# A change to a kernel

A Trainium2 kernel in Tile. Each change is traced through the code before it is run; then its result is given, and at the end why.

## The inputs

From the reference program:

~~~python
D_MODEL = 1024
BATCH = 1
SEQ = 512
DEPTH = 1
GRID_W = 64
CTX_LEN = 256
N_MOD = 9
FFN_DIM = 2816
RMS_EPS = 1e-6
S5_WIDTH = 512
S5_GROUP = 16
S5_GROUPS = S5_WIDTH // S5_GROUP
S5_STATE = 64
RWKV_WIDTH = 512
RWKV_HEAD = 64
RWKV_HEADS = RWKV_WIDTH // RWKV_HEAD
DECAY_LORA = 64
AAA_LORA = 64
GATE_LORA = 128
LN_X_EPS = 64e-5
CONV_K = 3
IN_COLS = S5_WIDTH + 3 * RWKV_WIDTH + 2 * DECAY_LORA + 2 * AAA_LORA + GATE_LORA + 2 * D_MODEL
kernel_name = 'hybrid_s5_rwkv7_macaron_prefix_dit'
_first_inputs = setup_inputs
_narrow_inputs = setup_inputs
~~~

The reference program's inputs, by name, type and shape:

~~~text
x: float32 [1, 512, 1024]
c: float32 [1, 1024]
ctx: float32 [1, 256, 1024]
c_ctx: float32 [1024]
w_mod: float32 [1, 1024, 9216]
b_mod: float32 [1, 9216]
norm_g: float32 [1, 3, 1024]
ffn_w_gate: float32 [1, 2, 1024, 2816]
ffn_w_up: float32 [1, 2, 1024, 2816]
ffn_w_down: float32 [1, 2, 2816, 1024]
w_in: float32 [1, 1024, 4480]
s5_A_re: float32 [1, 2, 32, 64]
s5_A_im: float32 [1, 2, 32, 64]
s5_log_dt: float32 [1, 2, 32]
s5_B_re: float32 [1, 2, 32, 64, 16]
s5_B_im: float32 [1, 2, 32, 64, 16]
s5_C_re: float32 [1, 2, 32, 16, 64]
s5_C_im: float32 [1, 2, 32, 16, 64]
s5_D: float32 [1, 512]
s5_w_glu: float32 [1, 512, 512]
s5_w_proj: float32 [1, 512, 1024]
rwkv_conv: float32 [1, 3, 3, 1536]
rwkv_w0: float32 [1, 2, 512]
rwkv_w2: float32 [1, 2, 64, 512]
rwkv_a0: float32 [1, 2, 512]
rwkv_a2: float32 [1, 2, 64, 512]
rwkv_g2: float32 [1, 128, 512]
rwkv_k_k: float32 [1, 512]
rwkv_k_a: float32 [1, 512]
rwkv_r_k: float32 [1, 8, 64]
rwkv_ln_g: float32 [1, 512]
rwkv_ln_b: float32 [1, 512]
rwkv_w_o: float32 [1, 512, 1024]
w_out: float32 [1, 1024, 1024]
final_g: float32 [1024]
~~~

## The kernel

This version passes the check below. Parts that the changes do not touch are left out, as marked.

~~~python
from contextlib import ExitStack, contextmanager
import numpy as np
import concourse.bass as bass
import concourse.bacc as bacc
from concourse import mybir
from concourse.tile import TileContext
F32 = mybir.dt.float32
F32R = mybir.dt.float32r
AF = mybir.ActivationFunctionType
OP = mybir.AluOpType
PSUM = bass.MemoryType.PSUM
DRAM = bass.MemoryType.DRAM
D, KT = 1024, 8
NX, NCT, NT = 512, 256, 768
FT = 22
G = 4
EPS = 1e-6
KAPPA = float(np.exp(-0.5))
GROUPS = [(g, min(FT, g + G)) for g in range(0, FT, G)]
M_U, M_R, M_K, M_V, M_WD, M_AD, M_GD, M_GA, M_GB = 0, 4, 8, 12, 16, 17, 18, 19, 27
C0X, CC0 = 8, 4
MARGIN = 0
INS0 = 7
INS = 2
MFB = 2
SPD = 0
WOL = 4
S5V = 600
S5Q = 3000
# ... lines 30 to 36 stand in the diff
S5O = 2
QLO = 3500
QHI = 6000
# ... lines 40 to 46 stand in the diff
WOK = 6
class Plan:
    RATE = {"V": (69, 1.04), "A": (75, 0.833), "P": (150, 2.1)}
    LAT = {"V": 130, "A": 145, "P": 90, "T": 197}
    def __init__(self, nc):
        self.nc = nc
        self.free = dict.fromkeys("VAPTSHD", 0.0)
        self.w, self.r, self.ev, self.streams = {}, {}, {}, []
        self.tick, self.work, self.cold = 0, 0.0, False
        self.filler, self.quota, self.recent = None, None, []
        for name, e in (("vector", "V"), ("scalar", "A"), ("gpsimd", "P"), ("tensor", "T"), ("sync", "S")):
            setattr(self, name, PlanEngine(self, getattr(nc, name), e))
    @property
    def t(self):
        return self.free["T"]
    @staticmethod
    def box(x):
        ap = x.ap
        if x.space in (PSUM, DRAM):
            return x.tensor.name, 0, 1, 0, 1
        p = ap[0][0]
        lo, p0 = x.offset % p, x.offset // p
        return x.tensor.name, lo, lo + 1 + sum((n - 1) * abs(d) for d, n in ap[1:]), p0, p0 + ap[0][1]
    @staticmethod
    def over(table, box):
        n, lo, hi, p0, p1 = box
        return [i for i in table.get(n, ()) if i[0] < hi and lo < i[1] and i[2] < p1 and p0 < i[3]]
    @staticmethod
    def put(table, box, t, e):
        n, lo, hi, p0, p1 = box
        table[n] = [i for i in table.get(n, ()) if not (lo <= i[0] and i[1] <= hi and p0 <= i[2] and i[3] <= p1 and
                                                        i[4] <= t)] + [(lo, hi, p0, p1, t, e)]
    def ready(self, x, e=None):
        return max([i[4] + (100 if e == "T" else 0) for i in self.over(self.w, self.box(x)) if e != "T" or i[5] != "T"],
                   default=0.0)
    def unread(self, x):
        return max([i[4] for i in self.over(self.r, self.box(x))], default=0.0)
    def step(self, e, cost, out, ins, work=0.0):
        t = self.free[e]
        for i in ins:
            t = max(t, self.ready(i, e))
        t = max(t, self.unread(out))
        if e == "T":
            while t // 3413 > self.tick:
                self.tick += 1
                self.cold = self.work < 2800
                self.work = 0.0
            self.work += work
            self.recent.append((t, work))
            cost *= 1 + self.cold
        end = t + cost
        self.free[e] = end
        end += self.LAT[e]
        self.put(self.w, self.box(out), end, e)
        for i in ins:
            self.put(self.r, self.box(i), end, e)
    def dma(self, out, src):
        t = max(self.free["S"], self.ready(src), self.unread(out))
        self.free["S"] = t + 50
        t = self.free["H"] = max(t, self.free["H"]) + 460
        t = self.free["D"] = max(t + 650, self.free["D"]) + out.nbytes() / 360.0
        self.put(self.w, self.box(out), t + 950, "D")
        self.put(self.r, self.box(src), t + 1000, "D")
    def add(self, gen, prio):
        self.streams.append([prio, gen, []])
        self.streams.sort(key=lambda s: s[0])
        return gen
    def post(self, name):
        self.ev[name] = self.t
    def when(self, needs):
        t = 0.0
        for n in needs or ():
            if isinstance(n, str):
                if n not in self.ev:
                    return None
            elif isinstance(n, tuple):
                t = max(t, self.free[n[0]] - n[1])
            else:
                w = self.ready(n)
                t = max(t, w + MARGIN if w else 0.0)
        return t
    def run(self, *until):
        while any(s[1] in until for s in self.streams):
            best, nxt, late = None, None, 0.0
# ... lines 131 to 143 left out
            for s in self.streams if best is None else ():
# ... lines 145 to 152 left out
                if nxt is None or r < nxt:
                    nxt = r
            if best is None:
                assert nxt is not None, [s[2] for s in self.streams]
                self.free["T"] = nxt
# ... lines 158 to 202 left out
class PlanPool:
    def __init__(self, plan, pool):
        self.plan, self.pool, self.rings = plan, pool, {}
    def tile(self, shape, dtype, name, tag=None, bufs=1):
        t = self.pool.tile(shape, dtype, name=name, tag=tag or name, bufs=bufs)
        n = t.tensor.name
        ring = self.rings.setdefault(tag or name, [])
        p = self.plan
        if len(ring) >= bufs:
            old = ring.pop(0)
            p.r[n] = [(0, 1 << 30, 0, 128, max(i[4] for i in p.w.pop(old, []) + p.r.pop(old, []) + [(0,) * 5]), "")]
        ring.append(n)
        return t
class Reg:
    def __init__(self, v, n, p0):
        self.v, self.n, self.p0, self.s = v, n, p0, "xc"[v]
        self.nt, self.nch = n // 128, n // 64
        self.half = [slice(i, i + 256) for i in range(0, n, 256)]
        self.names = "kv" if v else "kvr"
        self.cv, self.kn, self.pd, self.cvq, self.n_conv = {}, {}, {}, [], 0
class Kern:
# ... lines 224 to 231 left out
        return self.psp.tile([128, 512], F32, name=f"b{i}")
# ... lines 233 to 238 left out
        self.slots = [s for s in self.slots if s[0] is not pool]
# ... lines 240 to 258 left out
    def w_split(self):
# ... lines 260 to 269 left out
        r, sr = self.raw.pop(i)
        self.slots.remove(s)
        wh, wl = (s[0].tile([128, 8, 128], F32R, name=n, tag=f"{n}{s[1]}") for n in ("wh", "wl"))
        nc.scalar.copy(wh[:, :nb], r[:, :nb])
# ... lines 274 to 276 left out
        if sr[0] not in self.gone:
            self.raws.append(sr)
        self.wsp[i] = (wh, wl, s)
    def dense(self):
        yield ["go"]
        i = 0
        while i < len(self.items):
# ... lines 284 to 290 left out
            for _ in range(la):
# ... lines 292 to 296 left out
            for j in range(i, i + n):
                s = self.wsp.pop(j)[2]
                if s[0] not in self.gone:
                    self.slots.append(s)
# ... lines 301 to 309 left out
    def mm3(self, out, wh, wl, hi, lo, st, sp):
# ... lines 311 to 313 left out
        mm(out, wl, hi, start=False, stop=sp)
    @staticmethod
    def drain(*gens):
        for g in gens:
            for _ in g:
                pass
    def build(self):
        nc, tc, a, es = self.nc, self.tc, self.a, self.es
        self.X, self.C = X, C = Reg(0, NX, 4), Reg(1, NCT, 0)
        self.raw, self.wsp, self.n_load, self.n_split, self.late = {}, {}, 0, 0, None
        self.slots, self.raws, self.gone, self.end, self.items = [], [], set(), {}, []
        per = es.enter_context(self.pool("per"))
        self.W = es.enter_context(self.pool("W"))
        self.psp = es.enter_context(self.pool("psp", space=PSUM))
# ... lines 328 to 358 left out
        self.yd = D_("yd", 4, 128, 8, 64)
# ... lines 360 to 363 left out
        for i, it in enumerate(self.ffn_items(0, X)):
            self.items.append(it)
            if i >= INS0 and (i - INS0) % INS == 0 and win:
                self.items.append(win.pop(0))
# ... lines 368 to 380 left out
        with ExitStack() as pb:
# ... lines 382 to 388 left out
            X.sp = self.s5s.enter_context(self.pool("s5p"))
            X.hs = X.sp.tile([128, 65, 2, 32], F32, name="hs")
# ... lines 391 to 404 left out
    def mods01(self):
# ... lines 406 to 432 left out
        def done(j, u):
            if j == 1:
                self.mod_A(0, ks=slice(2 * u, 2 * u + 2))
            else:
                self.sch.post(f"mod{u}")
        yield from self.mod_run([(j, u) for u in range(4) for j in (1, 0)], self.wm, 4, lambda j: j + 1, loaded, step, done)
    def mod_run(self, todo, pool, bufs, bank, loaded=None, step=None, done=None):
        nc, ws = self.nc, []
        steps = [(j, u, k) for j, u in todo for k in (0, 4)]
        def load(n):
            while len(ws) < min(n, len(steps)):
                j, u, k = steps[len(ws)]
                if loaded:
                    loaded(len(ws))
                ws.append(pool.tile([128, 4, 256], F32, name="wmod", bufs=bufs))
                nc.sync.dma_start(ws[-1], self.a["wmod"][j, :, k:k + 4, u * 256:(u + 1) * 256])
                if loaded and len(ws) == len(steps):
                    loaded(len(ws))
        for n, (j, u, k) in enumerate(steps):
            load(n + bufs)
            if step:
                step(n)
            if k == 0:
                pr = self.bank(bank(j))[:, 0:256]
            yield [ws[n], self.zs]
            for i in range(4):
                nc.tensor.matmul(pr[i * 32:i * 32 + 32], self.zs[:, k + i], ws[n][:, i], start=k == 0, stop=k == 4)
# ... lines 460 to 462 left out
            nc.scalar.copy(row, pr)
# ... lines 464 to 467 left out
            ks = slice(2 * u, 2 * u + 2)
# ... lines 469 to 473 left out
        yield from self.mod_run([(j, u) for j in (5, 6, 7, 8) for u in range(4)], pool, 2, lambda j: 2)
# ... lines 475 to 525 left out
    def mod_A(self, i, variants=(0, 1), ks=slice(0, KT)):
# ... lines 527 to 532 left out
    def rsqrt(self, pool, src, n, scale, eps):
# ... lines 534 to 539 left out
        for _ in range(3):
# ... lines 541 to 566 left out
    def modulated(self, pool, src, pb, i, k, v, hl):
# ... lines 568 to 577 left out
        nc.scalar.copy(hi, h)
# ... lines 579 to 603 left out
    def ffn_items(self, l, r):
# ... lines 605 to 609 left out
        for gi, (g0, g1) in enumerate(GROUPS):
            for i, f in enumerate(range(g0, g1)):
                for s in range(2):
                    j = 2 * f + s
                    if j < lead:
                        out.append((wgu[l, f, s], 8, lambda *ws: self.gu_first(l, r, ws), lead))
                    elif f == FT - 1 and not r.v:
                        out.append((wgu[l, f, s], 8, lambda *ws: self.tail(l, r, ws), 4, [f"fp{l}x2"]))
                    else:
                        out.append((wgu[l, f, s], 8, lambda wh, wl, f=f, s=s: self.gu_mm(l, r, f, s, wh, wl), 1))
# ... lines 620 to 628 left out
        for h in range(2):
            out.append((wdn[l, 2 * h:2 * h + 2, :, p0:p1].rearrange("q p f e m -> p q (f e) m"), 8,
                        lambda *ws: self.down_last(l, r, ws), 2))
        return out
    def gu_first(self, l, r, ws):
        n = len(ws)
        px = [self.dbank()[:, :r.n] for _ in range(n)]
# ... lines 636 to 641 left out
    def tail(self, l, r, ws):
# ... lines 643 to 647 left out
        def half(s, c):
# ... lines 649 to 656 left out
            else:
                nc.vector.tensor_mul(prod[:, c], sil[:, c], px)
                nc.scalar.copy(ah[:, c], prod[:, c])
# ... lines 660 to 673 left out
    def gu_evac(self, l, r, f, s, px):
# ... lines 675 to 678 left out
        else:
# ... lines 680 to 683 left out
            nc.scalar.copy(ah, prod)
# ... lines 685 to 729 left out
        nc, a, sch, X, C = self.nc, self.a, self.sch, self.X, self.C
# ... lines 731 to 761 left out
        yield from self.mod_run([(2, u) for u in range(4)], self.wm, 4, lambda j: 2)
        self.mod_gp(0, 0.5)
        self.sch.post("gp0")
        yield from self.mod_run([(j, u) for j in (3, 4) for u in range(4)], self.wm, 4, lambda j: 2)
# ... lines 766 to 771 left out
    def ctx_run(self, es, wrs):
        X, C, sch = self.X, self.C, self.sch
        yield ["wm", "dl0c0", "hx17"]
        X.fp = es.enter_context(self.pool("fpx"))
# ... lines 776 to 795 left out
        s5s, C.sp = self.right("s5c")
        C.hs = C.sp.tile([128, 32, 2, 32], F32, name="hs")
# ... lines 798 to 806 left out
        X.fp2 = es.enter_context(self.pool("fpx2"))
        X.acc = [[X.fp2.tile([128, 256], F32, name=f"accx{b}{i}") for i in range(2)] for b in range(2)]
# ... lines 809 to 813 left out
    def s5_build(self, sb):
        nc, a = self.nc, self.a
        V, A_, Pg, PE = nc.vector, nc.scalar, nc.gpsimd, nc.tensor
        C = lambda n: sb.tile([128, 32], F32, name=n)
# ... lines 818 to 851 left out
        A_.activation(cs, th, AF.Sin, scale=0.5)
# ... lines 853 to 894 left out
        half = lambda n: sb.tile([128, 2, 256], F32, name=n, bufs=1 + (n == "X"))
# ... lines 896 to 901 left out
        todo = [(d, h2) for d in range(2) for h2 in range(8)]
# ... lines 903 to 906 left out
        def load(n, name, src):
            t = sb.tile([128, 2, 2, 16], F32, name=name, bufs=2)
            d, h2 = todo[n]
            c = slice(d * 16 + h2 * 2, d * 16 + h2 * 2 + 2)
            for i in range(2):
                nc.sync.dma_start(t[:, i], src[i, :, c])
            return t, c
        def outputs():
            nxt = load(0, "hc", a["s5C"])
            for n, (d, h2) in enumerate(todo):
                (Ct, c), nxt = nxt, load(n + 1, "hc", a["s5C"]) if n < 15 else None
                yield [Ct, ("V", S5V)]
                H, ms = half("H"), half("mh")
                ks = slice(1, 9) if d == 0 else slice(8, 0, -1)
                for o, (r0, b0, r1, b1, op) in enumerate(terms):
                    V.tensor_mul(r4(ms[:, 0]), bk(pw, r0, ks, c), bb(Ct[:, b0]))
                    V.tensor_mul(r4(ms[:, 1]), bk(pw, r1, ks, c), bb(Ct[:, b1]))
                    if o == 0:
                        V.tensor_tensor(H[:, 0], ms[:, 0], ms[:, 1], op=OP.subtract)
                    else:
                        V.scalar_tensor_tensor(H[:, 1], ms[:, 0], -1.0, ms[:, 1], op0=OP.mult, op1=OP.subtract)
                    yield [("V", S5V)]
                for r in range(2):
                    nc.sync.dma_start(self.Hd[2 * h2:2 * h2 + 2, :, d, r].rearrange("e p f -> p e f"),
                                      H[:, r].rearrange("p (e f) -> p e f", e=2))
            self.sch.post("s5h")
        self.sch.add(outputs(), S5P)
        nb, nx = load(0, "hb", a["s5B"]), load(0, "hk", a["s5C"])
        for n, (d, h2) in enumerate(todo):
            (B, c), (Ct, c) = nb, nx
            if n < 15:
                nb, nx = load(n + 1, "hb", a["s5B"]), load(n + 1, "hk", a["s5C"])
            yield [B, ("P", S5Q)]
            ks = slice(7, None, -1) if d == 0 else slice(0, 8)
# ... lines 941 to 946 left out
            for q in range(2):
                p = slice(q * 64, (q + 1) * 64)
# ... lines 949 to 952 left out
            for e in range(2):
                for r in range(2):
                    PE.transpose(pb[:, (2 * e + r) * 128:(2 * e + r + 1) * 128], xe(r, e), self.ident)
            st = sb.tile([128, 2, 256], F32, name="gst", bufs=1)
            A_.copy(st, pb.rearrange("p (e f) -> p e f", e=2))
            nc.sync.dma_start(self.GTd[2 * h2:2 * h2 + 2, :, d].rearrange("e p f -> p e f"), st)
            yield [cb]
            pk = self.bank(6)
            for e in range(2):
                o = pk[:, e * 32:(e + 1) * 32]
                PE.matmul(o, xe(0, e), cb[:, 0, e], start=True, stop=False)
                PE.matmul(o, xe(1, e), cb[:, 1, e], start=False, stop=True)
            ks = sb.tile([128, 64], F32, name="kst")
            A_.copy(ks, pk[:, 0:64])
            nc.sync.dma_start(Kd[d, :, h2 * 64:(h2 + 1) * 64], ks)
        yield ["s5h"]
        Kt, kz = [[half(n).rearrange("p a b -> p (a b)") for n in t] for t in (("X", "H"), ("ms", "mh"))]
        for d in range(2):
            nc.sync.dma_start(Kt[d], Kd[d])
        hi = slice(96, 128)
# ... lines 973 to 993 left out
    def win_items(self, r):
# ... lines 995 to 1003 left out
        for n, m in enumerate(order):
            if r.v == 0 and n < 3:
                out.append((self.a["win"][m], 8, lambda *ws: self.win_first(ws), 3))
            else:
                out.append((self.a["win"][m], 8, lambda wh, wl, m=m: self.win_mm(r, m, wh, wl), 1))
        return out
    def win_first(self, ws):
        X = self.X
        px = [self.dbank() for _ in ws]
# ... lines 1013 to 1017 left out
        X.n_conv = 1
# ... lines 1019 to 1038 left out
    def win_evac(self, r, m, px):
        nc = self.nc
        if m in (M_WD, M_AD):
# ... lines 1042 to 1045 left out
            for d in range(2):
                p, o = slice(d * 64, (d + 1) * 64), slice((1 - d) * 64, (2 - d) * 64)
                nc.scalar.copy(r.lt[w][d][p], t[p])
# ... lines 1049 to 1051 left out
        elif m < M_R:
            n = r.n // 8
            us = self.bp.tile([128, NX], F32, name="gst", bufs=1)[:, :r.n].rearrange("p (s c) -> p s c", c=n)
            nc.scalar.copy(us.rearrange("p s c -> p c s"), px.rearrange("p (c s) -> p c s", s=8))
# ... lines 1056 to 1064 left out
    def conv_evac(self, r, n, m, px):
        A_ = self.nc.scalar
# ... lines 1067 to 1069 left out
        if r.v:
            A_.copy(pad[:, 1:257], px)
        else:
            A_.copy(pad[:, 1:9, 1:65], px.rearrange("p (y x) -> p y x", x=64))
        A_.activation(o, px, AF.Copy, scale=self.cw[:, ch, 4:5])
        r.cvq.append((n, ch, o))
# ... lines 1076 to 1099 left out
    def v_rows(self, r):
        nc, q, nt = self.nc, r.q, r.nt
        for j in range(4):
# ... lines 1103 to 1109 left out
            nc.scalar.copy(vs, px.rearrange("p (b i) -> p b i", i=128))
# ... lines 1111 to 1117 left out
            nc.scalar.copy(vr[:, ::-1], px.rearrange("p (b i) -> p b i", i=128))
            nc.sync.dma_start(rows[4 + j], vr)
            self.sch.post(f"vr{r.s}{j}")
    def pa(self, r):
        nc, q, nch, e = self.nc, r.q, r.nch, r.s
        V, A_, Pg, PE = nc.vector, nc.scalar, nc.gpsimd, nc.tensor
        for j in range(4):
            ics = []
            for i in (2 * j, 2 * j + 1):
                d = i % 2
                p = slice(d * 64, (d + 1) * 64)
# ... lines 1129 to 1132 left out
                ics.append(ic)
                for w in range(2):
# ... lines 1135 to 1138 left out
                    js = slice(j * 128, (j + 1) * 128)
                    PE.matmul(bx, self.lw[w][d][:, js], t, start=True, stop=False)
                    PE.matmul(bx, self.ll[w][p, js], t[p], start=False, stop=True)
# ... lines 1142 to 1148 left out
            for i in (2 * j, 2 * j + 1):
# ... lines 1150 to 1162 left out
                if r.v:
                    A_.copy(self.Fe[:, d, j:j + 1], ep[:, nch - 1, 64:65])
# ... lines 1165 to 1168 left out
    def pn(self, r):
        nc, q, e, nch = self.nc, r.q, r.s, r.nch
        V, A_, PE = nc.vector, nc.scalar, nc.tensor
        for j in range(4):
# ... lines 1173 to 1181 left out
            for t in range(r.nt):
                PE.matmul(ps[:, 2 * t:2 * t + 2], sq[:, t * 128:(t + 1) * 128], self.blk2, start=True, stop=True)
            rt = self.rsqrt(q, ps[:, 0:nch], nch, 1.0, 1e-12)
            rb = q.tile([128, nch, 64], F32, name="rb", tag="sqk")
            A_.copy(rb, rt[:, :, None].to_broadcast([128, nch, 64]))
# ... lines 1187 to 1189 left out
            for t in range(r.nt):
                PE.transpose(px[:, t * 128:(t + 1) * 128], rb2[:, t * 128:(t + 1) * 128], self.ident)
# ... lines 1192 to 1196 left out
    def pb(self, r):
        nc, q, nch, e_ = self.nc, r.q, r.nch, r.s
        V, A_, Pg, PE = nc.vector, nc.scalar, nc.gpsimd, nc.tensor
        lo, hi = slice(0, 64), slice(64, 128)
        nr = 3 if r.v else 4
        for j in range(4):
            yield [f"pn{e_}{j}"]
            k = r.cv["k", j]
            kk, nkk = r.kn.pop(j)
# ... lines 1206 to 1208 left out
            for d in range(2):
                i = 2 * j + d
                yield [f"pa{e_}{i}"]
                ep, em, ic = r.pd.pop(i)
# ... lines 1213 to 1215 left out
                kts.append(kt)
# ... lines 1217 to 1235 left out
                for c in range(nch):
                    for h in range(2):
                        r_ = slice(h * 64, (h + 1) * 64)
                        for b in range(2):
                            o = h * 64 + b * 32
                            bs = slice(b * 32, (b + 1) * 32)
                            PE.matmul(pg[o:o + 32, c * 32:(c + 1) * 32], st[r_, c, h, bs], st[r_, c, 2, bs],
                                      start=True, stop=True)
                a1 = q.tile([128, nch, 32], F32, name="a1", bufs=2 - r.v)
                A_.copy(a1, pg[:, :nch * 32].rearrange("p (c t) -> p c t", t=32))
                ps = slice(r.p0, r.p0 + nch)
# ... lines 1247 to 1254 left out
            for h in range(2):
                p = slice(h * 64, (h + 1) * 64)
# ... lines 1257 to 1263 left out
            PE.matmul(pb, self.rkb, ks.rearrange("p c t -> p (c t)"), start=True, stop=True)
# ... lines 1265 to 1268 left out
    def b1_consts(self):
# ... lines 1270 to 1279 left out
        for w, n in enumerate(("w2", "a2")):
            for d in range(2):
                p = slice(d * 64, (d + 1) * 64)
# ... lines 1283 to 1285 left out
                nc.scalar.copy(self.lw[w][d], rw)
# ... lines 1287 to 1306 left out
    def rw_setup(self, pool):
# ... lines 1308 to 1311 left out
        for h in range(2):
            p = slice(h * 64, (h + 1) * 64)
# ... lines 1314 to 1321 left out
    def rw_solve(self, n, sl):
        nc = self.nc
        V, A_ = nc.vector, nc.scalar
        ti = self.dr.tile([2, 128, 32, 32], F32, name=f"ti{n}")
        tags = dict(tag="M", bufs=2) if n == 0 else {}
# ... lines 1327 to 1333 left out
        pr = sl.tile([128, 32, 32], F32, name="prod", tag="bt" if n == 0 else "prod", bufs=2 if n == 0 else 1)
        w = 0
        for t in range(1, 32):
            V.tensor_mul(pr[:, :t, :t], Tt[:, :t, :t],
                         AT[:, :t, t:t + 1].rearrange("p s o -> p o s").to_broadcast([128, t, t]))
            V.tensor_reduce(Tt[:, :t, t:t + 1].rearrange("p j o -> p (j o)"), pr[:, :t, :t],
# ... lines 1340 to 1345 left out
        A_.copy(Tr, Tt.rearrange("p j t -> p t j"))
# ... lines 1347 to 1352 left out
    def rw_load(self, p, r):
        nc, rw = self.nc, r.rw
        nr = 3 if r.v else 4
        L = self.Ls[p] = {}
        L["ab"] = ab = rw.tile([128, 8, nr, 64], F32, name="AB", bufs=2)
        nc.sync.dma_start(ab.rearrange("p c r t -> p c (r t)"),
                          self.abk[p].rearrange("p d j r t -> p (d j) (r t)")[:, :, 0:64 * nr])
        L["Z"] = Z = [rw.tile([128, 2, 8, 64], F32, name=f"Z{i}", bufs=2) for i in range(2)]
        v = self.vt[p * 64:(p + 1) * 64].rearrange("t c (q i) -> q t c i", q=2)
        for q in range(2):
            nc.sync.dma_start(Z[0][(1 - q) * 64:(2 - q) * 64, q], v[q])
    def rw_load2(self, p):
# ... lines 1365 to 1367 left out
        L["t1"] = t1 = self.rw.tile([128, 8, 32], F32, name="T11", bufs=2)
        v = ti.rearrange("k (i c q b) s t -> k i q b s c t", c=8, q=2, b=2)
        for q in range(2):
# ... lines 1371 to 1373 left out
            nc.sync.dma_start(t1[q * 64:q * 64 + 32], v[1, n, q, 0])
    def rw_gram(self, p, L, d):
        nc = self.nc
        ab, x = L["ab"], p >= 4
        M = L["M"]
        n = 2 if x else 1
        pb = [self.bank(2), self.bank(3)]
        for j in range(4):
            for q in range(2):
                r = slice(q * 64, (q + 1) * 64)
                c = d * 4 + j
                nc.tensor.matmul(pb[q][:, j * 128:j * 128 + 64 * n], ab[r, c, 0:2].rearrange("p r t -> p (r t)"),
                                 ab[r, c, 2:2 + n].rearrange("p r t -> p (r t)"), start=True, stop=True)
        for q in range(2):
            nc.vector.tensor_mul(M[:, d * 4:(d + 1) * 4, q, 0:n],
                                 pb[q].rearrange("p (e r t) -> p e r t", r=2, t=64)[:, :, 0:n],
                                 self.mask[:, None, 0:n].to_broadcast([128, 4, n, 64]))
    def rw_pre(self, r):
        nc, rw, sch = self.nc, r.rw, self.sch
        PE, A_ = nc.tensor, nc.scalar
        for p in range(r.p0, r.p0 + r.nch):
# ... lines 1395 to 1397 left out
            L = self.Ls[p]
            ab, Z = L["ab"], L["Z"]
# ... lines 1400 to 1403 left out
            L["M"] = M = rw.tile([128, 8, 2, 2 - r.v, 64], F32, name="M", bufs=2)
            yield [ab]
# ... lines 1406 to 1411 left out
            tt, t1 = L["tt"], L["t1"]
            yield [M, t1]
            pw = self.bank(2)
            for c in range(8):
                for q in range(2):
                    o = q * 64
                    PE.matmul(pw[o + 32:o + 64, c * 32:(c + 1) * 32], M[o:o + 32, c, q, 0, 32:64], t1[o:o + 32, c],
                              start=True, stop=True)
            w = rw.tile([128, 8, 32], F32, name="w", bufs=1)
            for q in range(2):
                s = slice(q * 64 + 32, q * 64 + 64)
                A_.copy(w[s], pw[s, 0:256].rearrange("p (c t) -> p c t", t=32))
            for q in range(2):
                s = slice(q * 64, (q + 1) * 64)
                A_.copy(M[s, :, q, 0], ab[s, :, 2])
            yield [w, tt]
            pt = self.bank(3)
            for c in range(8):
                for q in range(2):
                    o = q * 64
                    PE.matmul(pt[o:o + 32, c * 32:(c + 1) * 32], w[o + 32:o + 64, c], tt[o + 32:o + 64, c, 32:64],
                              start=True, stop=True)
            for q in range(2):
                s = slice(q * 64, q * 64 + 32)
                A_.copy(tt[s, :, 32:64], pt[s, 0:256].rearrange("p (c t) -> p c t", t=32))
            yield [Z[0]]
            for q in range(2):
                s = slice((1 - q) * 64, (2 - q) * 64)
                A_.copy(Z[1][s, q], Z[0][s, q])
            yield
            L["bt"] = bt = rw.tile([128, 8, 128], F32, name="bt", bufs=2)
            if p < 11:
                for d in range(2):
                    pb = self.bank((1, 7)[d])
                    for j in range(4):
                        c = d * 4 + j
                        PE.transpose(pb[:, j * 128:(j + 1) * 128], ab[:, c, 0:2].rearrange("p r t -> p (r t)"),
                                     self.ident)
                    A_.copy(bt[:, d * 4:(d + 1) * 4], pb.rearrange("p (j t) -> p j t", t=128))
                    yield
            sch.post(f"pre{p}")
    def rw_main(self, r):
        nc, rw, sch = self.nc, r.rw, self.sch
        PE, A_, V = nc.tensor, nc.scalar, nc.vector
        h2 = [slice(0, 64), slice(64, 128)]
        col = lambda c: slice(c * 64, (c + 1) * 64)
        fs = lambda p: self.Fs[:, p].rearrange("p d j -> p (d j)")[:, :, None].to_broadcast([128, 8, 64])
        for p in range(r.p0, r.p0 + r.nch):
            x, last = r.v == 0, p == 11
            yield [f"pre{p}"]
            L = self.Ls[p]
            M, ab, tt, Z, bt = L["M"], L["ab"], L["tt"], L["Z"], L["bt"]
            if p == r.p0:
                for q in range(2):
                    if p == 0:
                        nc.gpsimd.memset(Z[0][h2[q], q], 0.0)
                    else:
                        nc.gpsimd.tensor_mul(Z[0][h2[q], q], self.S[h2[q]], fs(3)[h2[q]])
            yield [M, Z[0]]
            pr = self.bank(4)
            for c in range(8):
                for q in range(2):
                    PE.matmul(pr[h2[q], col(c)], M[:, c, q, 0], Z[0][:, q, c], start=True, stop=True)
            R = rw.tile([128, 8, 64], F32, name="R", bufs=1)
            A_.copy(R, pr.rearrange("p (c t) -> p c t", t=64))
            yield [R, tt]
            psa = self.bank(4)
            for c in range(8):
                for q in range(2):
                    PE.matmul(psa[h2[q], col(c)], tt[h2[q], c], R[h2[q], c], start=True, stop=True)
            A_.copy(Z[1][h2[0], 0], psa[h2[0]].rearrange("p (c t) -> p c t", t=64))
            V.tensor_copy(Z[1][h2[1], 1], psa[h2[1]].rearrange("p (c t) -> p c t", t=64))
            yield [Z[1], bt] if not last else [Z[1]]
            if not last:
                pu = self.bank(6)
                for c in range(8):
                    for q in range(2):
                        PE.matmul(pu[h2[q], col(c)], bt[:, c, q * 64:(q + 1) * 64], Z[1][:, q, c], start=True, stop=True)
                t = self.S if p == 3 else rw.tile([128, 8, 64], F32, name="St", tag="R")
                for q in range(2):
                    V.tensor_add(t[h2[q]], Z[0][h2[q], q], pu[h2[q]].rearrange("p (c t) -> p c t", t=64))
                    if p != 3:
                        V.tensor_mul(self.Ls[p + 1]["Z"][0][h2[q], q], t[h2[q]], fs(p)[h2[q]])
                yield
            if x:
# ... lines 1497 to 1505 stand in the diff
                    k = cc if d == 0 else 7 - cc
                    dst = self.y[(k - 2) % 8 // 4][:, :, (k - 2) % 4 * 64:(k - 2) % 4 * 64 + 64]
                    if d:
                        dst = dst[:, :, ::-1]
                    if cc < 4:
                        A_.copy(dst, src)
                    else:
                        V.tensor_add(dst, dst, src)
            del self.Ls[p]
            sch.post(f"step{p}")
    def s5_u(self, r, t):
        U = r.sp.tile([128, 8, r.n // 8], F32, name="U", bufs=2)
        self.nc.sync.dma_start(U.rearrange("p g c -> p (g c)"), r.ud[t].rearrange("s (i g) c -> (s i) (g c)", g=8))
        return U
    def s5_in(self, r):
        nc, n = self.nc, r.n // 8
        PE, A_ = nc.tensor, nc.scalar
        yield [f"u{r.s}"]
        def load(pr):
            gt = r.sp.tile([128, 2, 2, 128], F32, name="gt", bufs=2 if r.v else HB)
            nc.sync.dma_start(gt.rearrange("p d r f -> p d (r f)"), self.GTd[pr])
            return gt
        U, gts = self.s5_u(r, 0), [load(0)]
        for t in range(4):
            Un = self.s5_u(r, t + 1) if t < 3 else None
            for e in range(4):
                pr = t * 4 + e
                gt = gts.pop(0)
                if pr + 1 < 16:
                    gts.append(load(pr + 1))
                yield [U, gt]
                pb = self.bank((1, 7)[e % 2])
                for d in range(2):
                    for i in range(2):
                        for q in range(2):
                            o = pb[q * 64:(q + 1) * 64, (d * 2 + i) * n:(d * 2 + i + 1) * n]
                            PE.matmul(o, gt[:, d, i, q * 64:(q + 1) * 64], U[:, e * 2 + q], start=True, stop=True)
                v = pb[:, 0:4 * n].rearrange("p (d r c) -> p d r c", d=2, r=2)
                h = (r.hs if r.v else r.hs[:, 1:65]).rearrange("p c r k -> p k r c")
                A_.copy(h[:, pr], v[:, 0])
                A_.copy(h[:, 16 + pr], v[:, 1, :, ::-1])
            U = Un
        self.sch.post(f"s5in{r.s}")
    def s5_rec(self, r):
        Pg, h = self.nc.gpsimd, r.hs
        yield [f"s5in{r.s}"]
# ... lines 1552 to 1559 stand in the diff
            Pg.tensor_add(h[:, c], t1, t2)
            yield [("P", RECP)]
        if r.v:
            Pg.tensor_copy(self.s5e, h[:, 31])
        self.sch.post(f"s5rec{r.s}")
    def s5_out(self):
        nc, X, rw = self.nc, self.X, self.X.sp
        PE, A_ = nc.tensor, nc.scalar
        yield ["s5recx"]
        def load(pr):
            H = rw.tile([128, 2, 2, 128], F32, name="gt", bufs=HB)
# ... lines 1571 to 1611 stand in the diff
        self.y = [yp.tile([128, 4, 256], F32, name=f"y{h}") for h in range(2)]
        self.cps, self.cp = self.right("cp")
        self.c_setup(self.cp)
        rws, X.rw = self.right("rw")
        self.rw_setup(X.rw)
        self.sos, svs = ExitStack(), ExitStack()
        self.so = self.sos.enter_context(self.pool("so"))
        sv = svs.enter_context(self.pool("sv"))
        def solves():
            for n in (1, 2):
                yield from self.rw_solve(n, sv)
            svs.close()
            sch.post("sv")
        def load():
            yield ["gd"]
            self.nc.sync.dma_start(self.sg, self.sgd)
            sch.post("sg")
        gens = [sch.add(g, p) for p, g in ((0, self.rw_main(X)), (1, self.rw_pre(X)), (1, solves()))]
        sch.post("b2")
        sch.filler, sch.quota = self.dn, (QLO, QHI)
        sch.add(self.s5_out(), S5O)
        sch.add(load(), 3)
        gens.append(sch.add(self.s5_post(pb), 3))
        sch.add(self.rw_post(0), 2)
        sch.run(*gens)
        sch.quota = None
        rws.close()
    def post_items(self):
        a = self.a
        for t in range(2):
            self.items.insert(len(self.items) - GLUP, (a["wglu"][t], 8, lambda wh, wl, t=t: self.glu_mm(t, wh, wl), 1))
        for n, h in (("wo", 0), ("wproj", 0), ("wo", 1), ("wproj", 1)):
            f = {"wo": self.wo_mm, "wproj": self.proj_mm}[n]
            for t in range(4):
                self.items.append((a[n][t], 8, lambda wh, wl, t=t, f=f, h=h: f(h, t, wh, wl), 1))
        t = 0
        for n in WOS:
            for i in range(n):
                self.items.append((a["wout"][t + i], 8, lambda *ws, t=t: self.wout_mm(t, ws), n))
            t += n
    def hl(self, pool, src, hi, lo):
        self.nc.scalar.copy(hi, src)
        self.nc.vector.tensor_sub(lo, src, hi.bitcast(F32))
    def dbank(self):
        self.alt += 1
        return self.bank(self.dbanks[self.alt % len(self.dbanks)])
    def wo_mm(self, h, t, wh, wl):
        nc, c = self.nc, self.X.half[h]
        for e in range(2):
            d = 2 * t + e
            yield [f"yb{h}2", f"yb{h}3"]
            yield [self.yb[1][:, :, c]]
            g = self.cp.tile([128, 256], F32, name="gt", bufs=2)
            nc.sync.dma_start(g, self.gates[8 + d][:, c])
            px = self.dbank()[:, 0:256]
            for k in range(4):
                self.mm3(px, wh[:, e * 4 + k], wl[:, e * 4 + k], self.yb[0][:, k, c], self.yb[1][:, k, c], k == 0, k == 3)
                yield
            nc.vector.tensor_mul(self.gb[:, d], g, px)
    def glu_mm(self, t, wh, wl):
        nc = self.nc
        yield ["yg3"]
        c = self.c1
        for e in range(2):
            m = 2 * t + e
            yield [self.yg[1]]
            px = self.dbank()
            for k in range(4):
                self.mm3(px, wh[:, e * 4 + k], wl[:, e * 4 + k], self.yg[0][:, k], self.yg[1][:, k], k == 0, k == 3)
                yield
            sg = c.tile([128, NX], F32, name="sg", bufs=2)
            nc.scalar.activation(sg, px, AF.Sigmoid)
            nc.vector.tensor_mul(sg, sg, self.ga[:, m])
            self.hl(c, sg, self.ya[0][:, m], self.ya[1][:, m])
        if t == 1:
            self.sch.post("glu")
    def proj_mm(self, h, t, wh, wl):
        nc, cp, c, late = self.nc, self.cp, self.X.half[h], None
        for e in range(2):
            d = 2 * t + e
# ... lines 1692 to 1700 left out
            nc.scalar.copy(hi, g)
# ... lines 1702 to 1706 left out
    def wout_mm(self, d0, ws):
        nc, X, n = self.nc, self.X, len(ws)
        yield ["c2"]
        px = [self.dbank() for _ in ws]
        if d0 + n < KT:
            yield from self.parts(px, ws, self.hx, [(s, range(KT), c, []) for c in X.half for s in range(n)])
            for s in range(n):
                self.wout_evac(d0 + s, px[s], slice(0, NX))
# ... lines 1715 to 1721 left out
        nc, X = self.nc, self.X
# ... lines 1723 to 1725 left out
    def c_setup(self, c):
# ... lines 1727 to 1735 left out
        for h in range(2):
            p = slice(h * 64, (h + 1) * 64)
            nc.gpsimd.memset(self.blk[p, p], 1.0)
            nc.gpsimd.memset(self.blk2[p, h:h + 1], 1.0)
    def s5_post(self, pb):
# ... lines 1741 to 1747 left out
        for t in range(4):
            yi = c.tile([128, 8, 64], F32, name="yi", bufs=1)
            nc.sync.dma_start(yi, self.yd[t].rearrange("(t o) g c -> (o g) t c", o=16))
# ... lines 1751 to 1756 left out
    def rw_post(self, h):
        nc, c, s, y = self.nc, self.cp, self.X.half[h], self.y[h]
        V, A_, Pg, PE = nc.vector, nc.scalar, nc.gpsimd, nc.tensor
# ... lines 1760 to 1762 left out
        ys = [y[:, 2 * i:2 * i + 2] for i in range(2)]
# ... lines 1764 to 1768 left out
        for i in range(2):
            pm = self.bank(bk[i])
            for e in range(2):
                PE.matmul(pm[:, e * 256:(e + 1) * 256], self.blk, ys[i][:, e], start=True, stop=True)
            V.scalar_tensor_tensor(flat(ys[i]), pm, -1.0 / 64, flat(ys[i]), op0=OP.mult, op1=OP.add)
        sq = T("sg")
        for i in range(2):
            A_.activation(sq[i], ys[i], AF.Square)
        yield sq
        ps = self.bank(bk[0])
        for i in range(2):
            for n in range(4):
                PE.matmul(ps[:, i * 8 + 2 * n:i * 8 + 2 * n + 2], sq[i][:, n // 2, n % 2 * 128:n % 2 * 128 + 128],
# ... lines 1782 to 1784 left out
        for i in range(2):
            A_.copy(flat(rb[i]).rearrange("p (c t) -> p c t", t=64),
                    rt[:, i * 8:i * 8 + 8, None].to_broadcast([128, 8, 64]))
        for i in range(2):
            yield [rb[i]]
            pb = self.bank(bk[i])
            for n in range(4):
                PE.transpose(pb[:, n * 128:(n + 1) * 128], flat(rb[i])[:, n * 128:(n + 1) * 128], self.ident)
            V.tensor_mul(flat(ys[i]), flat(ys[i]), pb)
# ... lines 1794 to 1796 left out
        for i in range(2):
            (Pg if i else V).tensor_add(bo[i], bo[i], ys[i])
        yield ["sg"]
        yield [self.sg]
        for i in range(2):
            yield [bo[i]]
            pg = self.bank(bk[i])
            for e in range(2):
                j = 2 * i + e
                PE.matmul(pg[:, e * 256:(e + 1) * 256], self.g2[:, j * 128:(j + 1) * 128], self.sg[:, s],
# ... lines 1807 to 1812 left out
            j = slice(2 * i, 2 * i + 2)
# ... lines 1814 to 1817 left out
        nc, tc, a, X = self.nc, self.tc, self.a, self.X
        c2 = pb.enter_context(self.pool("c2"))
        X.res = c2.tile([128, KT, NX], F32, name="x1c")
        X.acc = [[c2.tile([128, 256], F32, name=f"acc{b}{i}") for i in range(2)] for b in range(2)]
# ... lines 1822 to 1838 left out
        X.fp = X.fp2 = pb.enter_context(self.pool("fpC"))
# ... lines 1840 to 1849 left out
def layout(i):
# ... lines 1851 to 1875 left out
    C = lambda t: f(np.moveaxis(gq(t[0]), 4, 1).reshape(128, 32, 16))
# ... lines 1877 to 1903 left out
~~~

## The check

Each version is built for the chip and then run in the instruction-level simulator with its race detector on. The run must end, and the outputs must be finite and agree with the reference within bounds. A version can fail by a data race, a semaphore race, a deadlock, NaN or inf, wrong values, a read of memory that it has not written, or a refusal by the build. The simulator fills memory that was never written with NaN and refuses most reads of bytes that still belong to an earlier tile. Tile gives a tile its slot at its first write; tiles of one tag take their slots in the order in which the code first writes them, while other ready work may be reordered; a deadlock over slots is found when the kernel is built. The race detector takes semaphore waits and drains, with what follows from them, as order. Queue order serves between TensorE's matmuls and transposes, except in the row-tile case below; on another engine it does not order a compute instruction's write after an earlier compute instruction's read, whatever the distance. It also counts as data races, when nothing orders them, two engines on one PSUM bank and 32-partition quadrant, reads included; two matmuls from different row tiles of one tiling mode into one bank and quadrant; and two Pool instructions in which different Q7 cores both read or both write the same 16 partitions, the cores being counted from each operand's start partition. A wait on an engine's compute instruction covers its earlier compute instructions. Most reads of SBUF or PSUM bytes last written under another tensor's name are refused, padding included.

## Change 1, to the kernel above

~~~diff
--- before.py
+++ after.py
@@ -30,7 +30,6 @@
 MPV = 1200
 SPLIT_AT = 0
 S5P = 3
-S5Z = 2
 FILLP = 10
 RECP = 0
 GATE0 = 0
@@ -40,7 +39,7 @@
 WLA = 4
 GLUP = 4
 UAT = 0
-HB = 2
+HB = 4
 WOS = (3, 2, 3)
 WRS = 1
 WRR = 3
@@ -1497,9 +1496,12 @@
                 py = self.bank(4)
                 for c in range(8):
                     for q in range(2):
-                        o = py[h2[q], col(c)]
-                        PE.matmul(o, Z[1][:, q, c], M[:, c, q, 1], start=True, stop=False)
-                        PE.matmul(o, Z[0][h2[q], q, c], ab[h2[q], c, 3], start=False, stop=True)
+                        PE.matmul(py[h2[q], col(c)], Z[1][:, q, c], M[:, c, q, 1], start=c == 0, stop=False,
+                                  skip_group_check=True)
+                for c in range(8):
+                    for q in range(2):
+                        PE.matmul(py[h2[q], col(c)], Z[0][h2[q], q, c], ab[h2[q], c, 3], start=False, stop=True,
+                                  skip_group_check=True)
                 cc = p - 4
                 for d in range(2):
                     src = py[:, d * 256:(d + 1) * 256].rearrange("p (j t) -> p j t", t=64)
@@ -1552,8 +1554,8 @@
         if not r.v:
             Pg.tensor_copy(h[:, 0], self.s5e)
         for c in range(1, 32 if r.v else 64):
-            t1 = r.sp.tile([128, 2, 32], F32, name="t1", bufs=2)
-            t2 = r.sp.tile([128, 2, 32], F32, name="t2", bufs=2)
+            t1 = r.sp.tile([128, 2, 32], F32, name="t1")
+            t2 = r.sp.tile([128, 2, 32], F32, name="t2")
             Pg.tensor_mul(t1, self.arr, h[:, c - 1])
             Pg.tensor_mul(t2, self.aii, h[:, c - 1, ::-1])
             Pg.tensor_add(t1, t1, h[:, c])
@@ -1571,41 +1573,45 @@
             nc.sync.dma_start(H.rearrange("p d r f -> p (d r f)"), self.Hd[pr].rearrange("p d r f -> p (d r f)"))
             return H
         def load_t(t):
-            Tz = self.so.tile([128, 8, 128], F32, name="Tz", bufs=S5Z)
+            Tz = self.so.tile([128, 8, 128], F32, name="Tz", bufs=1)
             nc.sync.dma_start(Tz.rearrange("p g f -> p (g f)"),
                               self.KTe.rearrange("s i g f -> (s i) (g f)")[:, t * 1024:(t + 1) * 1024])
             return self.s5_u(X, t), Tz
-        nxt, hts = load_t(0), [load(i) for i in range(HB - 1)]
+        nxt, hts = load_t(0), [load(i) for i in range(HB - 2)]
         for t in range(4):
             U, Tz = nxt
-            nxt = load_t(t + 1) if t < 3 and S5Z > 1 else None
-            for e in range(4):
+            for e in (0, 2):
                 pr = t * 4 + e
-                H = hts.pop(0)
-                if pr + HB - 1 < 16:
-                    hts.append(load(pr + HB - 1))
-                yield [H, U, Tz, X.hs]
+                Hs = [hts.pop(0) for _ in range(2)]
+                hts += [load(i) for i in (pr + HB - 2, pr + HB - 1) if i < 16]
+                yield Hs + [U, Tz, X.hs]
                 py = [self.bank(1), self.bank(7)]
+                out = lambda b, q, hf: py[q][hf * 64:(hf + 1) * 64, b * 64:(b + 1) * 64]
+                for b in range(2):
+                    for q in range(2):
+                        for hf in range(2):
+                            g = (e + b) * 2 + q
+                            PE.matmul(out(b, q, hf), Tz[:, g, hf * 64:(hf + 1) * 64], U[:, g], start=b == 0, stop=False,
+                                      skip_group_check=True)
+                if e and t < 3:
+                    nxt = load_t(t + 1)
+                for b in range(2):
+                    for d in range(2):
+                        for r in range(2):
+                            for hf in range(2):
+                                for q in range(2):
+                                    p = slice(q * 64, (q + 1) * 64)
+                                    rhs = X.hs[p, 0:64, r, d * 16 + pr + b]
+                                    rhs = rhs if d == 0 else rhs[:, ::-1]
+                                    PE.matmul(out(b, q, hf), Hs[b][p, d, r, hf * 64:(hf + 1) * 64], rhs, start=False,
+                                              stop=d == 1 and r == 1, skip_group_check=True)
+                ys = self.so.tile([128, 4, 64], F32, name="ys", bufs=1)
                 for q in range(2):
-                    g = e * 2 + q
-                    p = slice(q * 64, (q + 1) * 64)
-                    for hf in range(2):
-                        m = slice(hf * 64, (hf + 1) * 64)
-                        o = py[q][m, 0:64]
-                        PE.matmul(o, Tz[:, g, m], U[:, g], start=True, stop=False)
-                        for d in range(2):
-                            for r in range(2):
-                                rhs = X.hs[p, 0:64, r, d * 16 + pr]
-                                rhs = rhs if d == 0 else rhs[:, ::-1]
-                                PE.matmul(o, H[p, d, r, m], rhs, start=False, stop=(d == 1 and r == 1))
-                ys = self.so.tile([128, 2, 64], F32, name="ys", bufs=1)
-                for q in range(2):
-                    A_.copy(ys[:, q], py[q][:, 0:64])
+                    A_.copy(ys.rearrange("p (b q) c -> p b q c", q=2)[:, :, q],
+                            py[q][:, 0:128].rearrange("p (b c) -> p b c", c=64))
                 yield [ys]
-                nc.sync.dma_start(self.yd[t, :, 2 * e:2 * e + 2], ys)
+                nc.sync.dma_start(self.yd[t, :, 2 * e:2 * e + 4], ys)
             self.sch.post(f"yd{t}")
-            if t < 3 and S5Z == 1:
-                nxt = load_t(t + 1)
     def phase_b2(self, pb):
         sch, X = self.sch, self.X
         self.yps, yp = self.right("yp")
~~~

### Trace

1. Hunks in order.
- `S5Z` is removed; both uses go in the last hunk.
- `HB` goes from 2 to 4: slots of tag `gt` in `X.sp` (`s5_in` for X, `s5_out`).
- `rw_main`: the `py` matmuls in bank 4 are split into a loop of 128-row matmuls and a loop of 64-row matmuls, `start=c == 0`, `skip_group_check=True`.
- `s5_rec`: `t1`, `t2` go from 2 slots to 1.
- `s5_out`: `Tz` gets one slot, two `pr` per trip, banks 1 and 7 use columns 0:128, `ys` becomes [128, 4, 64], and `load_t(t + 1)` moves into the middle of trip e = 2.

2. `rw_main`, written-bits. The output is `py[h2[q], col(c)]`. At c = 0, q = 0 starts on partitions 0-63 and q = 1 on partitions 64-127. The Trainium skill, "PSUM — Partial Sum Buffer", says a first matmul clears the bits of the whole bank on the quadrants it writes, and later matmuls overwrite where the bit is clear. So c = 1..7 overwrite columns 64..511, and the second loop adds once to each block. The q = 1 start covers quadrants 2-3 only and cannot clear the bits of q = 0. The sums equal the old ones.

3. `rw_main`, row tiles. The second loop reads `Z[0][h2[q], q, c]` and `ab[h2[q], c, 3]`: row tile 0 for q = 0, row tile 64 for q = 1, now back to back in bank 4. Do they meet in one bank and quadrant? Row tile 0 writes partitions 0-63 and row tile 64 writes partitions 64-127, for c = 0, 4 and 7 alike. The check counts a race only for a shared bank and quadrant, and `py[h2[q], ...]` separates them. The first loop contracts over 128 partitions, a different tiling mode, ordered by the TensorE queue. The previous user of bank 4, `psa`, is read by `A_` and `V` before the new `self.bank(4)` tile takes the slot.

4. `s5_rec`. With one slot, `t1` of trip c + 1 is first written after the release of `t1` of trip c, which follows `Pg.tensor_add(h[:, c], t1, t2)`. That reader needs only `t1` and `t2` of trip c and `h`, all earlier in code order, so no cycle forms at c = 1, 30 or 63. The write after read on Pool rests on the release of a new tile, for which Tile emits the wait. Every operand spans 128 partitions from 0, so each Q7 core stays on its own 16.

5. `gt` ring, 4 slots. Preload is `range(HB - 2)`: H0, H1. Trip pr = 0 pops H0, H1 and loads 2, 3: four live. Trip pr = 2 pops H2, H3 and loads 4, 5, which take the slots of H0, H1, whose readers were all written in trip 0. Trip pr = 12 loads 14, 15; trip pr = 14 asks for 16, 17, both cut by `i < 16`. All 16 are loaded once and `hts` never runs dry. The same tag served `s5_in(X)`, finished before `s5recx` is posted, so its slots are releasable. Both shapes are [128, 2, 2, 128].

6. `Tz` with one slot. `if e and t < 3: nxt = load_t(t + 1)` stands after the `Tz` matmuls of e = 2, which read g = (2 + b) * 2 + q = 4..7; e = 0 read g = 0..3. No reader of `Tz(t)` follows: the later loop reads `Hs` and `X.hs` only. The DMA of `Tz(t+1)` waits on matmuls that need `Tz(t)`, `U(t)` and banks 1 and 7, which are freed by the `ys` copies of trip e = 0. That copy needs the earlier `ys` store, which stands before this load on the sync queue. The later `ys` store of e = 2 sits behind the `Tz` load, but the load does not depend on it. H loads of the trip come earlier on the queue and depend on the previous trip only. The chain has no cycle.

7. `U` ring, 2 slots. `U(t+1)` takes the slot of `U(t-1)`, last read in trip e = 2 of t - 1. The local names `U, Tz` are rebound only at the top of the t loop, and `nxt` is set for t = 0, 1, 2.

8. `s5_out`, written-bits. `out(b, q, hf)` is bank (1, 7)[q], partitions hf * 64.., columns b * 64... For b = 0 four starts cover bank 1 quadrants 0-1, bank 1 quadrants 2-3, and the same for bank 7, one start per region. For b = 1, `start=False` meets clear bits in columns 64:128 and overwrites. The four (d, r) matmuls per block then add. Each block holds one `Tz` term and four `H` terms, as before, with index `d * 16 + pr + b` matching `Hs[b]` = H(pr + b); the largest is 16 + 15 = 31, inside 32.

9. `s5_out`, row tiles. The inner loop now alternates q, so row tiles 0 and 64 run adjacent. Row tile q writes only `py[q]`: bank 1 against bank 7. Within one bank every 64-row matmul of this stream comes from the same row tile. Between the first start and the last stop there is no `yield`, and the two bank tiles stay live until the copies, so the other users of banks 1 and 7 (such as `rw_pre`) wait for release and cannot clear bits in between.

10. Evacuation. `ys.rearrange("p (b q) c -> p b q c", q=2)[:, :, q]` is [128, 2, 64], equal to `py[q][:, 0:128]` split as (b, c). Entry b * 2 + q of `ys` goes to `yd[t, :, 2 * e + 2 * b + q]`, which is g = (e + b) * 2 + q. For e = 0 the store covers 0:4, for e = 2 it covers 4:8, inside the dimension of 8 in `D_("yd", 4, 128, 8, 64)`. All four entries are written, both hf halves of each column block are written, and ScalarE may read PSUM. `yd{t}` is still posted after both stores.

11. Space per partition. `gt`: 2 * 2 * 128 * 4 = 2048 bytes a slot, +4096 in `X.sp`. `t1`, `t2`: 256 bytes each, -512 in `X.sp`. `Tz`: 4096 bytes a slot, -4096 in `so`. `ys`: 512 to 1024, +512 in `so`. The net is 0 while `so` is open. `X.sp` opens earlier than `so`, so before `phase_b2` it is 3584 bytes larger. The other pools of that period are in lines left out, so the total cannot be formed.

12. `skip_group_check=True` is a new keyword that no printed line defines, and the Trainium skill does not say what the builder does with it. The pattern it accompanies, one start per bank and quadrant with disjoint columns, is the idiom the PSUM page gives as working. The planner's interleaving shifts with the new costs; its selection lines are left out.

13. Weighing. No printed line yields a certain fault. The riskiest new accesses are the `start=False` first writes into columns cleared by another block's start, closed by `start=c == 0` and `start=b == 0` landing once per bank half, and the single-slot `Tz` load, closed by its place after the last `Tz` matmul. The open risks are the roughly 3 KiB growth of `X.sp` before `so` opens, a build refusal, and a slot cycle from changed interleaving. The forecast is a pass.

Verdict before the run: it passes the check (chance of passing: 77 in 100).

### Result

The version passed the check. It also gave the right result on a Trainium2 chip.

## Why change 1 passed

A near version deadlocked:

~~~text
DeadlockException: Deadlock detected!
Tile b1_12223 (needed by I-12224, InstMatmult from kernel.py::168) is waiting for a slot of tag 'b1' (without tag= or offset=, a tile's tag is its name) of pool 'psp' (bufs=1); all of that tag's slots are held by b1_12188.
If the tiles on a line above must be live at the same time, raise bufs= for their tag or give some of them another tag.
  line 1906, in kernel: with TileContext(nc) as tc, ExitStack() as es:
~~~

From that version to this one:

~~~diff
--- before.py
+++ after.py
@@ -1596,5 +1596,4 @@
                 if e and t < 3:
                     nxt = load_t(t + 1)
-                yield
                 for b in range(2):
                     for d in range(2):
~~~

The easiest place to break was the hold on banks 1 and 7 in `s5_out`. `self.bank(i)` returns a tile named `b{i}` from pool `psp`, and the message shows tag `b1` with `bufs=1`. The rule comes from the message and from Tile's slot order: tiles of one tag are first written in code order, and with `bufs=1` the next needs the slot released by the last reader of the previous one.

`py = [self.bank(1), self.bank(7)]` is first written by the `Tz` matmuls and released only by the `ys` copies. The near version has a `yield` after `nxt = load_t(t + 1)`, in the middle of that span. There the planner may run another stream. `rw_pre` is added in the same `phase_b2` and takes `self.bank((1, 7)[d])` for its `PE.transpose` calls, so it is likely the owner of b1_12223; the message names no stream. I-12224 then waits for the slot held by b1_12188, while the accumulating matmuls of that tile, and so its copy, are written later and likely stand behind it on TensorE.

In the passing version no `yield` lies between taking `py` and `A_.copy(ys...)`; the next is `yield [ys]`, after the last read of both banks. The span is written as one run, as in the code before the change.

The trace in hindsight. The forecast was right. Step 9 decided it: "Between the first start and the last stop there is no `yield`". It used that fact against cleared written-bits and did not name the slot deadlock on `b1` that the same absence prevents. Step 13 ranked the `start` flags and the `Tz` slot as riskiest and left a slot cycle as a general doubt. Step 1 miscounts: the last hunk removes three uses of `S5Z` (`bufs=S5Z`, `S5Z > 1` and `S5Z == 1`), not two as "both uses" says; the slip does not bear on the forecast. Step 11 (space total) and step 12's planner selection rested on left-out lines, and its `skip_group_check` doubt on what the skill does not say. The pass settles that the build accepts the space and the keyword and finds no slot cycle; the chip run confirms the sums of steps 2 and 8.

To carry over. When a change splits one stream's use of a single-slot PSUM tile into stages, check that no `yield` falls between the tile's first write and its last read while another stream that takes the same bank tag can be scheduled.
